# A change to a kernel

A Trainium2 kernel in Tile. Each change is traced through the code before it is run; then its result is given, and at the end why.

## The inputs

From the reference program:

~~~python
D_MODEL = 2048
BATCH = 1
SEQ = 256
DEPTH = 1
GRID_W = 64
CTX_LEN = 256
EPS = 1e-6
A_WIDTH = D_MODEL // 2
A_HEAD = 64
A_HEADS = A_WIDTH // A_HEAD
A_DECAY_RANK = 64
A_ICLR_RANK = 64
A_LN_EPS = 64e-5
B_WIDTH = D_MODEL // 2
B_HEADS = 4
B_KEY = B_WIDTH // 2
B_DK = B_KEY // B_HEADS
B_DV = B_WIDTH // B_HEADS
B_GATE_RANK = 16
B_GATE_NORM = 16.0
B_CHUNK = 64
IN_SIZES = (3 * A_WIDTH, A_WIDTH, 2 * A_DECAY_RANK, 2 * A_ICLR_RANK,
            B_KEY, B_KEY, B_WIDTH, B_WIDTH, 2 * B_GATE_RANK, D_MODEL, D_MODEL)
P_IN = 3 * A_WIDTH + A_WIDTH + 2 * A_DECAY_RANK + 2 * A_ICLR_RANK + 2 * B_KEY + 2 * B_WIDTH + 2 * B_GATE_RANK + 2 * D_MODEL
kernel_name = "hybrid_rwkv7_gla_gated_dit_layer"
_first_inputs = setup_inputs
_narrow_inputs = setup_inputs
~~~

The reference program's inputs, by name, type and shape:

~~~text
x: float32 [1, 256, 2048]
c: float32 [1, 2048]
ctx: float32 [1, 256, 2048]
c_ctx: float32 [2048]
w_mod: float32 [1, 2048, 6144]
b_mod: float32 [1, 6144]
norm_g: float32 [1, 2048]
w_in: float32 [1, 2048, 11552]
conv_w: float32 [1, 3, 3, 3072]
a_w0: float32 [1, 2, 1024]
a_w2: float32 [1, 2, 64, 1024]
a_a0: float32 [1, 2, 1024]
a_a2: float32 [1, 2, 64, 1024]
a_k_k: float32 [1, 1024]
a_k_a: float32 [1, 1024]
a_r_k: float32 [1, 16, 64]
a_lnx_g: float32 [1, 1024]
a_lnx_b: float32 [1, 1024]
b_gk_w2: float32 [1, 2, 16, 512]
b_gk_b: float32 [1, 2, 512]
b_norm_g: float32 [1, 256]
w_a: float32 [1, 1024, 2048]
w_b: float32 [1, 1024, 2048]
w_out: float32 [1, 2048, 2048]
final_g: float32 [2048]
~~~

## The kernel

This version passes the check below. Parts that the changes do not touch are left out, as marked.

~~~python
from contextlib import ExitStack
import concourse.bass as bass
import concourse.tile as tile
from concourse import mybir
from concourse.masks import make_identity
F32 = mybir.dt.float32
F32R = mybir.dt.float32r
BF = mybir.dt.bfloat16
I32 = mybir.dt.int32
AF = mybir.ActivationFunctionType
OP = mybir.AluOpType
AX = mybir.AxisListType
PSUM = bass.MemoryType.PSUM
D = 2048
P = 128
KT = D // P
C_R, C_K, C_V, C_ZA, C_LW, C_LA = 0, 1024, 2048, 3072, 4096, 4224
C_Q, C_KB, C_VB, C_ZB, C_LG, C_GA, C_GB = 4352, 4864, 5376, 6400, 7424, 7456, 9504
KDEC = 0.6065306597126334 * 0.5
PAR = {}
# ... lines 21 to 28 left out
        per = 0
# ... lines 30 to 58 left out
class Claim:
    def __init__(self, group, shape, name, *deps):
        self.group, self.shape, self.name, self.deps = group, shape, name, deps
class Issue:
# ... lines 63 to 67 left out
        self.at, self.rd, self.rings, self.free_at, self.tracks = {}, {}, {}, {}, []
# ... lines 69 to 77 left out
    def box(ap):
        st, n = ap.ap[0]
        p0, c0 = divmod(ap.offset, st) if st else (0, ap.offset)
# ... lines 81 to 150 left out
    def tile(self, pool, shape, dt, name, tag, bufs):
        r = self.rings.setdefault((pool.name, tag), [])
        x = pool.tile(shape, dt, name=name, tag=tag, bufs=bufs)
        if len(r) >= bufs:
            self.free_at[x.tensor.name] = self.rd.get(r[-bufs], 0.0)
        r.append(x.tensor.name)
        return x
    def keep(self, x):
        self.kept[x.tensor.name] = {}
        return x
    def bank(self, group):
# ... lines 162 to 170 left out
    def rel(self, x):
        nm = x.tensor.name
        b = self.bank_of.pop(nm)
        self.busy.discard(b)
        self.bank_free[b] = self.rd.get(nm, 0.0)
    def spawn(self, prio, gen, name=""):
        self.n += 1
        tr = [prio, self.n, gen, None, name, 0.0, None]
        self.tracks.append(tr)
        self.tracks.sort(key=lambda x: (x[0]() if callable(x[0]) else x[0], x[1]))
        self.step(tr, None)
# ... lines 182 to 249 left out
        self.__dict__.update(iss=iss, eng=eng, key=key, lazy=lazy)
# ... lines 251 to 262 left out
        self.iss, self.pool, self.name = iss, pool, pool.name
    def tile(self, shape, dt, name, tag=None, bufs=1):
        if tag is None:
            return self.pool.tile(shape, dt, name=name)
        return self.iss.tile(self.pool, shape, dt, name, tag, bufs)
# ... lines 268 to 272 left out
def hybrid_layer(tc, a, out):
    nc = tc.nc
    es = ExitStack()
    with es:
        es.enter_context(tc.manual_schedule())
        cp = es.enter_context(tc.tile_pool(name="const", bufs=1))
        ps = es.enter_context(tc.tile_pool(name="ps", bufs=1, space=PSUM))
        wp = es.enter_context(tc.tile_pool(name="w", bufs=1))
        dp = es.enter_context(tc.tile_pool(name="spill", bufs=1, space=bass.MemoryType.DRAM))
        global ISS
        iss = ISS = Issue(ps, {"acc": (0, 1, 2, 3), "pa": (4, 5, 6, 7), "gg": (4, 5, 6, 7), "st": (2,), "u1": (3,), "py": (4,),
                         "g3": (5, 6, 7), "o2": (2, 3),
                         "f4": (0, 1, 2, 3, 4, 5), "s2": (6, 7),
                         "xp": (0, 1, 2, 3, 4, 5, 7)})
        rel = iss.rel
        engs = (nc.vector, "dve"), (nc.scalar, "act"), (nc.gpsimd, "pool"), (nc.tensor, "pe"), (nc.sync, "dma")
        V, S, G, T, Q = (Eng(iss, e, k, False) for e, k in engs)
        DV, AC, PO, PE, DM = (Eng(iss, e, k, True) for e, k in engs)
        w_in = a["w_in"][0]
        w_mod = a["w_mod"][0]
        CTX, LAT, ALL = slice(0, 256), slice(256, 512), slice(0, 512)
        hes = ExitStack()
        hp = Pool(iss, hes.enter_context(tc.tile_pool(name="h", bufs=1, side="right")))
        hH = hp.tile([P, KT, 512], F32R, name="hH")
        hL = hp.tile([P, KT, 512], F32R, name="hL")
# ... lines 298 to 300 left out
        groups = [names[:4], names[4:], "c0", "c1"]
# ... lines 302 to 308 left out
        sp = Pool(iss, ses.enter_context(tc.tile_pool(name="start", bufs=1)))
# ... lines 310 to 312 left out
        def load_vec(g, col):
            st = sp.tile([P, P], F32, name="vst", tag="vst", bufs=4)
            n, c0 = 0, col
# ... lines 316 to 330 left out
        def load_x(tt):
            xt = sp.tile([P, D], F32, name="xt", tag="xt", bufs=4)
            src = a["ctx"][0] if tt < 2 else a["x"][0]
            Q.dma_start(xt, src[(tt % 2) * P:(tt % 2) * P + P, :])
            xts.append(xt)
# ... lines 336 to 338 left out
        for x in later:
            Q.dma_start(*x)
        later.clear()
        wms = []
        KGROUPS = [(k, 2) for k in range(0, KT, 2)]
        wm_order = [(P * b0, nk * P, r) for k0, nk in KGROUPS for b0 in (k0, 16 + k0) for r in range(2 * nk)]
        def load_wm():
            if len(wms) < len(wm_order):
                c0, w, r = wm_order[len(wms)]
                wm = sp.tile([P, 1024 // w, w], F32, name="wm", tag="wm", bufs=6)
                rows = P * 1024 // w
                Q.dma_start(wm, w_mod[rows * r:rows * r + rows, c0:c0 + w].rearrange("(k p) c -> p k c", p=P))
                wms.append(wm)
            if later:
                Q.dma_start(*later.pop(0))
        for tt in range(2, 4):
            load_x(tt)
        for g in groups[1:]:
            col = load_vec(g, col)
        for _ in range(6):
            load_wm()
        ident = cp.tile([P, P], F32, name="ident")
        make_identity(nc, ident)
        J = sp.tile([P, 64], F32, name="J")
        K = sp.tile([P, 64], F32, name="K")
        m_ab = cp.tile([P, 2, 2, 64], F32, name="m_ab")
        m_r = cp.tile([P, 2, 2, 64], F32, name="m_r")
        m_g = hp.tile([P, 2, 64], F32, name="m_g")
        bo = cp.tile([P, P], F32, name="bo")
        G.memset(bo, 0.0)
# ... lines 369 to 388 left out
        def vec_block(k):
            st, n, c0 = vst[k]
            pt = yield Claim("gg", [P, P], "vpt", st)
# ... lines 392 to 446 left out
        jobs = []
        state = {}
        class Job:
            def __init__(self, src, chunks, accs, mm, done, gate=None, half_gate=None, take=None, skip=False, hold=None):
                self.src, self.chunks, self.accs, self.mm, self.done = src, chunks, accs, mm, done
                self.gate, self.half_gate = gate, half_gate
                self.take, self.skip, self.hold = take, skip, hold
                self.pos, self.tiles, self.left = 0, None, 2 * len(chunks)
        halves = []
        st = {"job": None, "raws": 0}
# ... lines 457 to 476 left out
        iss.dbg = dbg
# ... lines 478 to 543 left out
        def add_cm(src, c0, which, sl, prio, fn, take=None, skip=False, bank="acc"):
# ... lines 545 to 559 left out
        DONE = set()
        xT = sp.tile([P, KT, 512], F32, name="xT")
        def norm_track():
# ... lines 563 to 567 left out
            rs = yield from rsqrt(sp, ss, [P, 4], "rx")
            for q in range(4):
                for tt in range(4):
                    iss.spawn(2, flip_track(q, tt, rs), "flip")
        def flip_track(q, tt, rs):
            x = xts[tt][:, 512 * q:512 * q + 512]
            yield DV.tensor_scalar(x, x, rs[:, tt:tt + 1], None, op0=OP.mult)
            pt = yield Claim("xp", [P, 4, P], "xpt", x)
            yield [PE.transpose(pt[:, k, :], x[:, k * P:k * P + P], ident) for k in range(4)]
            yield (AC.copy if (q + tt) % 4 else DV.tensor_copy)(xT[:, 4 * q:4 * q + 4, tt * P:tt * P + P], pt)
            rel(pt)
            DONE.add(("x", q, tt))
        def mod_track():
            yield lambda: "cs" in DONE
            n = 0
            for k0, nk in KGROUPS:
                for b0 in (k0, 16 + k0):
                    pg = yield Claim("s2", [P, nk * P], "pg", wms[n])
                    for r in range(2 * nk):
                        wm = wms[n]
                        yield [PE.matmul(pg[32 * k:32 * k + 32, :], cs[:, 4 * r + k, :], wm[:, k, :],
                                         start=r == 0, stop=r == 2 * nk - 1) for k in range(4)]
                        load_wm()
                        n += 1
                    iss.spawn(0, mod_block(pg, b0, nk), "mod")
        def mod_block(pg, b0, nk):
            gv = sp.tile([P, nk * P], F32, name="gv", tag="gv", bufs=1)
            yield AC.copy(gv, pg)
            rel(pg)
            pt = yield Claim("s2", [P, nk, 4, 32], "pm", gv)
            yield [PE.transpose(pt[:, j].rearrange("p g m -> p (g m)"), gv[:, j * P:j * P + P], ident) for j in range(nk)]
            mv = modv[:, b0:b0 + nk, :]
            yield DV.tensor_reduce(mv, pt[:, :, :, 0:2].rearrange("p j g m -> p j m g"), axis=AX.X, op=OP.add)
            rel(pt)
            yield DV.tensor_tensor(mv, mv, vv("b_mod", b0, nk)[:, :, None].to_broadcast([P, nk, 2]), op=OP.add)
            DONE.add(("mod", b0))
        def mod_cols(group, gv, w, b0, nk):
            pm = yield Claim(group, [P, nk, 2], "pm", gv)
            yield [PE.matmul(pm[:, j, :], gv[:, j * P:j * P + P], w, start=True, stop=True) for j in range(nk)]
            yield DV.tensor_tensor(modv[:, b0:b0 + nk, :], pm, vv("b_mod", b0, nk)[:, :, None].to_broadcast([P, nk, 2]),
                                   op=OP.add)
            rel(pm)
            DONE.add(("mod", b0))
        def apply_track():
            for k0, nk in KGROUPS:
                yield lambda: ("mod", k0) in DONE and ("mod", 16 + k0) in DONE and all(("x", k0 // 4, t) in DONE for t in range(4))
                sc = sp.tile([P, 4, 2], F32, name="sc", tag="sc", bufs=2)[:, 0:nk, :]
                yield DV.scalar_tensor_tensor(sc, modv[:, 16 + k0:16 + k0 + nk, :], 1.0,
                                              vv("norm_g", k0, nk)[:, :, None].to_broadcast([P, nk, 2]),
# ... lines 617 to 674 left out
        def tg_track(acc, j, i):
# ... lines 676 to 679 left out
            rel(acc)
            yield DM.dma_start(tgs[j][i], tg)
            S_tg.n += 1
            DONE.add(("tg", j, i))
        gl = {}
        def gk_track(h, gp):
            yield lambda: "lg" in DONE and (h == 0 or ("gla1", h - 1) in DONE)
            w2p = gl["w2p"]
            for d in range(2):
                for g in range(4):
                    Q.dma_start(w2p[32 * g + 16 * d:32 * g + 16 * d + 16, d, :], a["b_gk_w2"][0, d][:, P * h:P * h + P])
            ge = gp.tile([P, 2, 512], F32, name="ge", tag="ge", bufs=1)
            gm = gp.tile([P, 2, 512], F32, name="gm", tag="gm", bufs=1)
            for d in range(2):
                pg = yield Claim("gg", [P, 512], "pgk", gl["lg"], w2p)
                yield PE.matmul(pg, w2p[:, d, :], gl["lg"], start=True, stop=True)
                b = vv("b_gk_b", 4 * d + h)
                yield AC.activation(ge[:, d, :], pg, AF.Abs, bias=b)
                yield DV.tensor_scalar(gm[:, d, :], pg, b, 0.0, op0=OP.add, op1=OP.min)
                rel(pg)
# ... lines 700 to 704 left out
        def gla_track(h, gp):
# ... lines 706 to 709 left out
            for d in range(2):
                gi = gm[:, d, :]
# ... lines 712 to 727 left out
                bt = gp.tile([P, 4], F32, name="bt", tag="bt", bufs=2)
# ... lines 729 to 778 left out
            at = gp.tile([P, 2, 64], F32, name="at", tag="at", bufs=1)
            yield DV.tensor_tensor(at, am[:, :, 0, :], am[:, :, 1, :], op=OP.add)
            ons = []
            for tt in range(2):
# ... lines 783 to 793 left out
                on = gp.tile([P, 256], F32, name="on", tag="on", bufs=2)
# ... lines 795 to 800 left out
                ons.append(on)
            DONE.add(("gla1", h))
            for j in range(2):
                yield lambda: ("b", 2 * h + j) in szs
                pT = yield Claim("gg", [P, 2, P], "pT", *ons)
                yield [PE.transpose(pT[:, tt, :], ons[tt][:, j * P:j * P + P], ident) for tt in range(2)]
# ... lines 807 to 809 left out
                rel(pT)
                yield DM.dma_start(yb[:, 2 * h + j, :], sz)
                S_sz.n += 1
# ... lines 813 to 823 stand in the diff
                yield b[i:i + n]
        def ch(ap):
# ... lines 826 to 831 stand in the diff
            wl = fp.tile([P, 2, 2, P], F32, name="wl", tag="wl", bufs=1)
            for i, nm in enumerate(("a_w2", "a_a2")):
                for hf in range(2):
                    Q.dma_start(wl[half(hf), i], a[nm][0][:, :, P * p:P * p + P].rearrange("d r c -> r d c"))
# ... lines 836 to 838 left out
            yield [PO.tensor_tensor(wL[half(d)], wl[half(d), :, d, :], wH[half(d), :, d, :], op=OP.subtract) for d in range(2)]
            def low_rank(o, i, d):
                return [PE.matmul(o, wH[:, i, d, :], low[:, i, d, :], start=True, stop=False),
                        PE.matmul(o, wL[half(d), i, :], low[half(d), i, d, :], start=False, stop=True)]
            kc = fp.tile([P, 512], F32, name="kc", tag="kc", bufs=1)
            Q.dma_start(kc, kv[p][0])
            ar = RW["ar"]
            sq = iss.tile(fp, [P, 512], F32, "sq", "t0", 2)
            yield AC.activation(sq, kc, AF.Square, scale=vv("a_k_k", p))
            pq = yield Claim("g3", [P, 512], "pq", sq)
            yield PE.matmul(pq, bo, sq, start=True, stop=True)
            rs = iss.tile(fp, [P, 512], F32, "rs", "t0", 2)
            yield [AC.activation(rs, pq, AF.Ln, bias=e12), AC.activation(rs, rs, AF.Exp, scale=-0.5)]
            rel(pq)
# ... lines 853 to 859 stand in the diff
                dr = slice(64 * d, 64 * d + 64)
                pw = yield Claim("g3", [P, 512], "pw", wL, wH)
                yield low_rank(pw, 0, d)
# ... lines 863 to 865 left out
                pal = yield Claim("g3", [P, 512], "pal", wL, wH)
                yield low_rank(pal, 1, d)
                yield DV.tensor_scalar(tw, tw, 1.0, None, op0=OP.add)
                C = iss.tile(fp, [P, 512], F32, "C", "C", 1)
                yield chunk_cumsum(C, tw, d == 1)
# ... lines 871 to 880 left out
                yield [AC.activation(inc, ch(C), AF.Exp, scale=-KDEC), AC.activation(C, C, AF.Exp, scale=KDEC)]
                t1 = iss.tile(fp, [P, 512], F32, "t1", "t2", 1)
                yield DV.scalar_tensor_tensor(t1, ta, 1.0, kn, op0=OP.add, op1=OP.mult)
                for g in range(2):
                    e4 = end[:, 4 * g:4 * g + 4]
# ... lines 886 to 911 stand in the diff
        def bv_track(p, xp, rc, rk):
            k0 = rk
            yield DV.scalar_tensor_tensor(rk, rc, vv("a_r_k", p), k0, op0=OP.mult, op1=OP.mult)
            S_rc.n += 1
            yield lambda: (p < 2 or ("post", p - 2) in DONE) and ("vc", p) in DONE
            vc = RW["vc", p]
            pb = yield Claim("g3", [P, 256], "pb", rk)
            yield PE.matmul(pb, bo, rk, start=True, stop=True)
            bv = xp.tile([P, 256], F32, name="bv", tag="bv", bufs=2)
            yield DV.tensor_tensor(bv, pb, vc[:, LAT], op=OP.mult)
            rel(pb)
            RW[p]["bv"] = bv
            DONE.add(("bv", p))
            DONE.add(("fe", p))
        def v_track(p, fp):
            yield lambda: p == 0 or ("vdone", p - 1) in DONE and ("bv", p - 1) in DONE
# ... lines 928 to 997 stand in the diff
                tm = fp.tile([P, 256], F32, name="tm", tag="tm", bufs=PAR.get("tmb", 2))
                tv = tm[hs, 0:n * j].rearrange("p (a b) -> p a b", b=j)
                yield PO.tensor_tensor(tv, M[:, j + 1:32, j:j + 1].to_broadcast([64, n, j]),
                                       M[:, j:j + 1, 0:j].to_broadcast([64, n, j]), op=OP.mult)
# ... lines 1002 to 1004 left out
            pH = yield Claim("g3", [P, 16, 32], "pH", Lin)
            hq = int(PAR.get("hq", 16))
            for u in range(0, 16, hq):
                yield [PE.matmul(pH[q, u + x, :], RW["GMo"][q, u + x, :], RW["Lin"][q, u + x, :], start=True, stop=True,
                                 tile_position=(q.start, q.start)) for x in range(hq) for q in qs]
            yield AC.copy(GMo, pH[hs])
            rel(pH)
            W = RW["Lin"].rearrange("p a b -> p (a b)").rearrange("p (i u) -> p u i", u=32)
            yield DV.transpose(W[hs].rearrange("p u i -> p i u"), M)
            pZ = yield Claim("g3", [P, 16, 32], "pZ", GMo, Lin)
            for u in range(0, 16, hq):
                yield [PE.matmul(pZ[64 * hd:64 * hd + 32, u + x, :], RW["GMo"][qs[hd], u + x, :], W[qs[hd], 16 + u + x, :],
                                 start=True, stop=True, tile_position=(qs[hd].start, 64 * hd)) for x in range(hq) for hd in range(2)]
            yield lambda: p < 2 or ("sc1", p - 2) in DONE
            for hd in range(2):
                for blk in range(2):
                    r = slice(64 * hd + 32 * blk, 64 * hd + 32 * blk + 32)
                    yield (DV.tensor_copy if hd else AC.copy)(Z[r, :, 32 * blk:32 * blk + 32], W[qs[hd], 16 * blk:16 * blk + 16, :])
                yield (DV.tensor_copy if hd else AC.copy)(Z[64 * hd:64 * hd + 32, :, 32:64], pZ[64 * hd:64 * hd + 32])
            rel(pZ)
            s["Z"] = Z
# ... lines 1026 to 1061 stand in the diff
                if i == 4:
                    pY = yield Claim("py", [P, 4, 64], "pY")
# ... lines 1064 to 1078 stand in the diff
                rel(p1)
                pU = [None, None]
                for hd in range(2):
# ... lines 1082 to 1088 stand in the diff
                yield [PE.matmul(pS[half(hd), d, :], BK[:, hd, i, d, :], UV[:, i, d, hd, :], start=True, stop=True)
                       for d, hd in DH]
                if i >= 4:
                    yield [PE.matmul(pY[half(hd), chunk(i, d) - 4, :], GMr[:, hd, i - 4, d, :], UV[:, i, d, hd, :],
                                     start=False, stop=i == 7, skip_group_check=True) for d, hd in DH]
                Sn = xp.tile([P, 2, 64], F32, name="Sn", tag="Sn", bufs=2)
                if i == 0:
                    yield [DV.tensor_scalar(Sn[:, d, :], pS[:, d, :], Dt[:, i, d:d + 1], None, op0=OP.mult) for d in range(2)]
                else:
                    yield [DV.scalar_tensor_tensor(Sn[:, d, :], pS[:, d, :], Dt[:, i, d:d + 1], SD[:, d, :],
                                                   op0=OP.mult, op1=OP.add) for d in range(2)]
                rel(pS)
# ... lines 1101 to 1107 stand in the diff
            yield DV.tensor_reduce(mu, pY, axis=AX.X, op=OP.add)
            yield DV.tensor_scalar(mu, mu, 1.0 / 64, None, op0=OP.mult)
            xc = xp.tile([P, 4, 64], F32, name="xc", tag="xc", bufs=1)
            yield DV.tensor_tensor(xc, pY, mu[:, :, None].to_broadcast([P, 4, 64]), op=OP.subtract)
            rel(pY)
            xq = xp.tile([P, 4, 64], F32, name="xq", tag="yt", bufs=1)
            DONE.add(("sc", p))
            yield AC.activation(xq, xc, AF.Square)
            var = xp.tile([P, 4], F32, name="var", tag="var", bufs=2)
            yield DV.tensor_reduce(var, xq, axis=AX.X, op=OP.add)
            yield DV.tensor_scalar(var, var, 1.0 / 64, 64e-5, op0=OP.mult, op1=OP.add)
            rl = yield from rsqrt(xp, var, [P, 4], "rl")
            yield DV.tensor_tensor(xc, xc, rl[:, :, None].to_broadcast([P, 4, 64]), op=OP.mult)
            yield lambda: ("a", p) in szs and ("fe", p) in DONE
            pt = yield Claim("g3", [P, 4, 64], "pyt", xc)
# ... lines 1123 to 1126 left out
            yield AC.activation(yt, pt.rearrange("p c t -> p (c t)"), AF.Identity, scale=vv("a_lnx_g", p),
                                bias=vv("a_lnx_b", p))
            rel(pt)
            yield DV.tensor_tensor(yt, yt, s["bv"], op=OP.add)
            yield DV.scalar_tensor_tensor(yt, yt, 0.5, sz, op0=OP.mult, op1=OP.mult)
            S_sz.n += 1
            if p < 7:
                yield DM.dma_start(ya[p], yt)
            else:
                yield from y_split(0, 7, 1, yt[:, None, :])
            DONE.add(("post", p))
        def y_split(i, k, n, y):
            H, L = mg["yH", i][:, k:k + n, :], mg["yL", i][:, k:k + n, :]
            yield AC.copy(H, y)
            yield DV.tensor_sub(L, y, H)
            for j in range(k, k + n):
                DONE.add(("y", i, j))
        NFIRST = 6
        def first_mm(ts, H, L, k0, nk, c0):
            j0 = (c0 - C_K) // P
            for k in range(nk):
                kk = k0 + k
                for j in range(H.shape[2] // P):
                    cc = slice(P * j, P * j + P)
                    yield three(ts[j0 + j], kk, False, H[:, k, cc], L[:, k, cc], hH[:, kk, :], hL[:, kk, :],
                                kk == 0, kk == KT - 1)
        def first_done(ts):
            DONE.add("first")
            for n, j in enumerate((0, 1, 3, 4, 5, 2)):
                iss.spawn(PAR.get("pkv", 8), kv_track(ts[j], j, 0), f"kv{j}")
        jobs.append(Job(w_in, [x for q in range(0, KT, 4) for x in
                               ((q, 2, C_K, 512), (q + 2, 2, C_K, 512), (q, 4, C_K + 512, 256))],
                        [Claim("f4", [P, 512], "acc") for _ in range(NFIRST)], first_mm, first_done,
                        gate=lambda: hready[0] > 1, half_gate=lambda k: lambda: hready[0] >= k))
        def evac(fn, key):
            def g(acc):
                yield fn(acc)
                rel(acc)
                DONE.add(key)
            return g
        def low_track(acc, i):
            t = pools["gla"].tile([P, 512], F32, name="lo", tag="ge", bufs=1)
            yield AC.activation(t, acc, AF.Tanh) if i == 0 else AC.copy(t, acc)
            rel(acc)
            for d in range(2):
                dr = slice(64 * d, 64 * d + 64)
                yield AC.copy(low[dr, i, d, :], t[dr])
                yield DV.tensor_sub(low[64 - 64 * d:128 - 64 * d, i, d, :], t[dr], low[dr, i, d, :])
            DONE.add(("low", i))
        add_cm(w_in, C_LW, "h", ALL, 5, lambda acc: low_track(acc, 0), bank="s2")
        add_cm(w_in, C_LA, "h", ALL, 5, lambda acc: low_track(acc, 1), bank="s2")
        def lg_track(gp):
            wg = gp.tile([P, 2, 512], F32, name="wg", tag="ge", bufs=1)[:, 0, :].rearrange("p (k c) -> p k c", c=32)
            yield DM.dma_start(wg, w_in[:, C_LG:C_LG + 32].rearrange("(k p) c -> p k c", p=P))
            pg = yield Claim("gg", [P, 512], "plg", wg)
            for k in range(0, KT, 4):
                for x in (hH, hL):
                    yield [PE.matmul(pg[32 * g:32 * g + 32, :], wg[:, k + g, :], x[:, k + g, :].bitcast(F32),
# ... lines 1185 to 1227 left out
        def gate_track():
            def load(i):
                n, k = divmod(i, KT)
                gw.append(pools["gla"].tile([P, 512], F32, name="gw", tag="gw", bufs=2))
# ... lines 1232 to 1304 left out
        OUT = [(0, 512), (512, 512), (1024, 512), (1536, 256), (1792, 256)]
        def add_out(n):
            c0, w = OUT[n]
# ... lines 1308 to 1328 left out
        def out_track(n, i, acc):
            mp = mg["p2"]
            c0, w = OUT[n]
# ... lines 1332 to 1353 left out
        lp = Pool(iss, es.enter_context(tc.tile_pool(name="hlat", bufs=1, reuse_waits="tile")))
        low = lp.tile([P, 2, 2, 512], F32R, name="low")
# ... lines 1356 to 1359 left out
        pools["com"] = Pool(iss, es.enter_context(tc.tile_pool(name="com", bufs=1, reuse_waits="tile")))
        S_kv.n = 2
        ges = ExitStack()
        gp = pools["gla"] = Pool(iss, ges.enter_context(tc.tile_pool(name="gla", bufs=1, reuse_waits="tile")))
# ... lines 1364 to 1373 left out
        gl["lg"] = gp.tile([P, 512], F32, name="lg")
        gl["ones"] = one2[:, 0:1].to_broadcast([P, 256])
        iss.spawn(3, lg_track(gp), "lg")
        for h in range(4):
            iss.spawn(3, gk_track(h, gp), f"gk{h}")
            iss.spawn(4, gla_track(h, gp), f"gla{h}")
        iss.run(lambda: all(("kv", p, j) in DONE for p in range(8) for j in range(2))
                and all(("gla", h) in DONE and ("mod", 32 + 4 * h) in DONE for h in range(4)) and "lat" in DONE)
        ges.close()
        hes.close()
        state["b0"] = iss.small
        iss.groups["acc"] = (0, 1)
        xes, fes = ExitStack(), ExitStack()
        xp = Pool(iss, xes.enter_context(tc.tile_pool(name="rwx", bufs=1, reuse_waits="tile")))
        fp = Pool(iss, fes.enter_context(tc.tile_pool(name="rwf", bufs=1, side="right", reuse_waits="tile")))
        ies = ExitStack()
# ... lines 1390 to 1396 stand in the diff
        RW["Z"] = [iss.keep(xp.tile([P, 16, 64], F32, name=f"Z{i}")) for i in range(2)]
# ... lines 1398 to 1407 stand in the diff
            iss.spawn(PAR.get("pgg", 5), gg_track(p, ip, xp), f"gg{p}")
            iss.spawn(3, inv_track(p, ip, xp), f"inv{p}")
            iss.spawn(4, mv_track(p, ip, xp), f"mv{p}")
            iss.spawn(2, sc_track(p, xp), f"sc{p}")
        iss.run(lambda: ("gg", 7) in DONE and ("fe", 7) in DONE)
        fes.close()
        if PAR:
            print("WB", iss.small - state["b0"])
        DONE.add("C")
        p1 = Pool(iss, es.enter_context(tc.tile_pool(name="mrg1", bufs=1, side="right", reuse_waits="tile")))
        mg["tgfree"] = Slots(TG)
        mg["mB"] = p1.tile([P, KT, 256], F32, name="mB")
        mg["yH", 1] = p1.tile([P, 8, 256], F32R, name="yH1")
        mg["yL", 1] = p1.tile([P, 8, 256], F32R, name="yL1")
# ... lines 1422 to 1455 left out
        mg["p0"] = Pool(iss, es.enter_context(tc.tile_pool(name="mrg0", bufs=1, side="right", reuse_waits="tile")))
# ... lines 1457 to 1467 left out
        def tail_prep():
# ... lines 1469 to 1475 left out
            for q in range(4):
# ... lines 1477 to 1479 left out
                pg = yield Claim("g3", [P, 4, P], "pgb")
# ... lines 1481 to 1523 left out
~~~

## The check

Each version is built for the chip and then run in the instruction-level simulator with its race detector on. The run must end, and the outputs must be finite and agree with the reference within bounds. A version can fail by a data race, a semaphore race, a deadlock, NaN or inf, wrong values, a read of memory that it has not written, or a refusal by the build. The simulator fills memory that was never written with NaN and refuses most reads of bytes that still belong to an earlier tile. Tile gives a tile its slot at its first write; tiles of one tag take their slots in the order in which the code first writes them, while other ready work may be reordered; a deadlock over slots is found when the kernel is built.

## Change 1, to the kernel above

~~~diff
--- before.py
+++ after.py
@@ -813,11 +813,6 @@
             DONE.add(("gla", h))
         def chunk(i, d):
             return i if d == 0 else (3 - i if i < 4 else 11 - i)
-        def keys(o, bk, rhs, hd, r, c):
-            if hd == 0:
-                return [PE.matmul(o, bk[r, c].rearrange("p a b -> p (a b)"), rhs, start=True, stop=True)]
-            return [PE.matmul(o[0:64], bk[r, c, 1, :], rhs, start=True, stop=True),
-                    PE.matmul(o[64:128], bk[r, c, 0, :], rhs, start=True, stop=True)]
         def pieces(b, n):
             n = int(n)
             for i in range(0, len(b), n):
@@ -826,6 +821,8 @@
             return ap.rearrange("p (c t) -> p c t", t=64)
         def half(hd):
             return slice(64 * hd, 64 * hd + 64)
+        def rows(p):
+            return half(p % 2), half(1 - p % 2)
         RW = {}
         def fe_track(p, fp, xp):
             yield lambda: p == 0 or ("feat", p - 1) in DONE
@@ -853,7 +850,7 @@
             kn = fp.tile([P, 512], F32, name="kn", tag="kn", bufs=1)
             yield DV.scalar_tensor_tensor(kn, kc, vv("a_k_k", p), rs, op0=OP.mult, op1=OP.mult)
             Dt = xp.tile([P, 8, 2], F32, name="Dt", tag="Dt", bufs=3)
-            yield lambda: p == 0 or ("gg", p - 1) in DONE and ("bv", p - 1) in DONE
+            yield lambda: p == 0 or all((x, p - 1) in DONE for x in ("gg", "bt", "bv"))
             k0 = fp.tile([P, 256], F32, name="k0", tag="k0", bufs=1)
             bks, exps = [], []
             for d in range(2):
@@ -886,26 +883,28 @@
                     yield DV.tensor_copy(Dt[:, 4 * g:4 * g + 4, d], e4 if d == 0 else e4[:, ::-1])
                 bk = iss.tile(fp, [P, 8, 2, 64], F32, "bk", "bk", 2)
                 yield AC.activation(ta, ta, AF.Identity, scale=kah[:, p:p + 1], bias=kai[:, p:p + 1])
-                bo_ = bk[:, :, 0, :] if d == 0 else bk[:, :, 0, ::-1]
+                xb = p % 2
+                bo_ = bk[:, :, xb, :] if d == 0 else bk[:, :, xb, ::-1]
                 yield DV.scalar_tensor_tensor(bo_, ch(t1), -0.5, ch(C), op0=OP.mult, op1=OP.mult)
                 kd = iss.tile(fp, [P, 512], F32, "kd", "t1", 2)
                 yield DV.tensor_tensor(kd, kc, ta, op=OP.mult)
-                yield DV.tensor_tensor(bk[:, :, 1, :], ch(kd), ch(C), op=OP.mult)
+                yield DV.tensor_tensor(bk[:, :, 1 - xb, :], ch(kd), ch(C), op=OP.mult)
                 if d == 0:
                     yield AC.copy(k0, kd[:, LAT])
                 else:
                     yield DV.tensor_tensor(k0, k0, kd[:, LAT], op=OP.add)
                 bks.append(bk)
                 exps.append((inc, exc))
+                iss.spawn(PAR.get("pbt", 5), bt_track(p, d, bk), "bt")
             yield lambda: p == 0 or ("gg", p - 1) in DONE and ("aq", p - 1) in DONE
             kn8 = kn.rearrange("p (h i t) -> p i h t", h=2, t=64)
             for d in range(2):
-                ao = ar[d][:, :, 0:3:2, :] if d == 0 else ar[d][:, ::-1, 0:3:2, ::-1]
+                ao = ar[:, d, :, 0:2, :] if d == 0 else ar[:, d, ::-1, 0:2, ::-1]
                 yield DV.tensor_tensor(ao, kn8, exps[d][1].rearrange("p (h i) t -> p i h t", h=2), op=OP.mult)
             yield lambda: p in rcs
             rc = rcs[p]
             for d in range(2):
-                yield DV.tensor_tensor(ar[d][:, :, 3, :] if d == 0 else ar[d][:, ::-1, 3, :], ch(rc), exps[d][0][:, 4:8, :], op=OP.mult)
+                yield DV.tensor_tensor(ar[:, d, :, 2, :] if d == 0 else ar[:, d, ::-1, 2, :], ch(rc), exps[d][0][:, 4:8, :], op=OP.mult)
             RW.setdefault(p, {}).update(ar=ar, bks=bks, Dt=Dt)
             DONE.add(("feat", p))
             iss.spawn(PAR.get("pbv", 4), bv_track(p, xp, rc, k0), "bv")
@@ -928,70 +927,80 @@
             vc = RW["vc", p] = fp.tile([P, 512], F32, name="vc", tag="vc", bufs=1)
             yield DM.dma_start(vc, kv[p][1])
             DONE.add(("vc", p))
+        def past(p, i):
+            return lambda: p < 2 or ("st", p - 2, i) in DONE
+        def bt_track(p, d, bk):
+            BK = RW["BK"][p % 2]
+            for g in range(2):
+                yield past(p, 4 * g + 3)
+                pt = yield Claim("g3", [P, 4, P], "pbt", bk)
+                yield [PE.transpose(pt[:, n, :], bk[:, 4 * g + n].rearrange("p a b -> p (a b)"), ident) for n in range(4)]
+                o = BK[:, :, 4 * g:4 * g + 4, d, :].rearrange("p h i c -> p i h c")
+                yield AC.copy(o if d == 0 else o[:, ::-1], pt.rearrange("p n (h c) -> p n h c", h=2))
+                rel(pt)
+            DONE.add(("bt", p) if ("bt", p, 1 - d) in DONE else ("bt", p, d))
         def gg_track(p, fp, xp):
             yield lambda: ("feat", p) in DONE
             s = RW[p]
             ar, bks = s["ar"], s["bks"]
             GM, GMr, BK = s["GM"], s["GMr"], s["BK"] = tuple(RW[n][p % 2] for n in ("GM", "GMr", "BK"))
-            def past(i):
-                return lambda: p < 2 or ("st", p - 2, i) in DONE
-            left = [12]
+            left = [6]
             def done():
                 left[0] -= 1
                 if not left[0]:
                     DONE.add(("gg", p))
-            def ev_c(pg, hd, i2):
-                yield DV.tensor_tensor(GM[:, hd, 2 * i2:2 * i2 + 2], pg[:, :, :, 0, :],
-                                       m_ab[:, hd, None].to_broadcast([P, 2, 2, 64]), op=OP.mult)
-                yield AC.copy(BK[:, hd, 2 * i2:2 * i2 + 2], pg[:, :, :, 1, :])
+            def mask(m):
+                return m[:, p % 2, None].to_broadcast([P, 2, 2, 64])
+            def ev_c(pg, i2):
+                for hd in range(2):
+                    yield DV.tensor_tensor(GM[:, hd, 2 * i2:2 * i2 + 2], pg[:, hd], mask(m_ab), op=OP.mult)
                 rel(pg)
                 done()
-            def ev_l(pg, hd, i):
-                yield DV.tensor_tensor(GM[:, hd, 4 + i], pg[:, :, 1, :], m_ab[:, hd], op=OP.mult)
-                yield DV.tensor_tensor(GMr[:, hd, i], pg[:, :, 2, :], m_r[:, hd], op=OP.mult)
-                yield AC.copy(BK[:, hd, 4 + i], pg[:, :, 0, :])
+            def ev_l(pg, i):
+                yield DV.tensor_tensor(GM[:, :, 4 + i], pg[:, :, :, 0, :], mask(m_ab), op=OP.mult)
+                yield DV.tensor_tensor(GMr[:, :, i], pg[:, :, :, 1, :], mask(m_r), op=OP.mult)
                 rel(pg)
                 done()
             for i2 in range(2):
-                yield past(2 * i2 + 1)
+                yield past(p, 2 * i2 + 1)
+                pg = yield Claim("g3", [P, 2, 2, 2, 64], "pgc", *bks, ar)
+                b = []
                 for hd in range(2):
                     r = half(hd)
-                    pg = yield Claim("g3", [P, 2, 2, 2, 64], "pgc", *bks, *ar)
-                    b = []
                     for ii in range(2):
                         for d in range(2):
-                            c = chunk(2 * i2 + ii, d)
-                            b += keys(pg[:, ii, d], bks[d], ar[d][r, 2 * i2 + ii, 0:2, :], hd, r, c)
-                    yield from pieces(b, PAR.get("gq", 99))
-                    iss.spawn(3, ev_c(pg, hd, i2), "evc")
+                            bk = bks[d][r, chunk(2 * i2 + ii, d)]
+                            b += [PE.matmul(pg[half(x), hd, ii, d, :], bk[:, x, :], ar[r, d, 2 * i2 + ii, 0, :], start=True, stop=True)
+                                  for x in range(2)]
+                yield from pieces(b, PAR.get("gq", 99))
+                iss.spawn(3, ev_c(pg, i2), "evc")
             for i in range(4):
-                yield past(4 + i)
+                yield past(p, 4 + i)
+                pg = yield Claim("g3", [P, 2, 2, 2, 64], "pgl", *bks, ar)
+                b = []
                 for hd in range(2):
                     r = half(hd)
-                    pg = yield Claim("g3", [P, 2, 3, 64], "pgl", *bks, *ar)
-                    b = []
-                    for d in range(2):
-                        c = chunk(4 + i, d)
-                        b += keys(pg[:, d], bks[d], ar[d][r, i, 1:4, :], hd, r, c)
-                    yield from pieces(b, PAR.get("gq", 99))
-                    iss.spawn(3, ev_l(pg, hd, i), "evl")
+                    b += [PE.matmul(pg[:, hd, d], bks[d][r, chunk(4 + i, d)].rearrange("p a b -> p (a b)"), ar[r, d, i, 1:3, :],
+                                    start=True, stop=True) for d in range(2)]
+                yield from pieces(b, PAR.get("gq", 99))
+                iss.spawn(3, ev_l(pg, i), "evl")
         def inv_track(p, fp, xp):
             yield lambda: ("gg", p) in DONE and (p < 2 or ("gi", p - 2) in DONE)
             s = RW[p]
             GM, Z = s["GM"], RW["Z"][p % 2]
-            h0 = 64 * (p % 2)
+            h0 = u0 = 64 * (p % 2)
             hs = slice(h0, h0 + 64)
             qs = [slice(h0 + 32 * hd, h0 + 32 * hd + 32) for hd in range(2)]
             Lin, M, GMo = (RW[n][hs] for n in ("Lin", "M", "GMo"))
             for hd in range(2):
                 for blk in range(2):
-                    r = slice(64 * hd + 32 * blk, 64 * hd + 32 * blk + 32)
+                    r = slice(u0 + 32 * blk, u0 + 32 * blk + 32)
                     cc = slice(32 * blk, 32 * blk + 32)
                     yield AC.copy(RW["Lin"][qs[hd]].rearrange("p t u -> p u t")[:, 16 * blk:16 * blk + 16, :],
                                   GM[r, hd, :, :, cc].rearrange("p i d t -> p (i d) t"))
             yield DV.transpose(M.rearrange("p i c -> p (i c)"), Lin.rearrange("p t u -> p (t u)"))
             for hd in range(2):
-                yield AC.copy(RW["GMo"][qs[hd]], GM[64 * hd:64 * hd + 32, hd, :, :, 32:64].rearrange("p i d t -> p (i d) t"))
+                yield AC.copy(RW["GMo"][qs[hd]], GM[u0:u0 + 32, hd, :, :, 32:64].rearrange("p i d t -> p (i d) t"))
             iss.spawn(3, aq_track(p, xp), "aq")
             for j in range(1, 31):
                 n = 31 - j
@@ -1026,36 +1035,36 @@
             DONE.add(("gi", p))
         def aq_track(p, xp):
             s = RW[p]
-            ar, GM = s["ar"], s["GM"]
-            rq = s["rq"] = xp.tile([P, 2, 4, 64], F32, name="rq", tag="rq", bufs=2)
-            for d in range(2):
-                yield DM.dma_start(rq[:, d], ar[d][:, :, 3, :])
-                for hd in range(2):
-                    for g in range(2):
-                        yield DM.dma_start(GM[half(hd), hd, 4 * g:4 * g + 4, d, :], ar[d][half(hd), :, 2 * g, :])
+            ar, GM, rq = s["ar"], s["GM"], RW["rq"]
+            us = rows(p)[0]
+            for hd in range(2):
+                for g in range(2):
+                    for d in range(2):
+                        yield DM.dma_start(GM[us, hd, 4 * g:4 * g + 4, d, :], ar[half(hd), d, :, g, :])
+                yield DM.dma_start(rq[us, :, :, hd, :], ar[half(hd), :, :, 2, :])
             DONE.add(("aq", p))
         def mv_track(p, fp, xp):
             yield lambda: ("vc", p) in DONE
             UV, vc = RW["UV"], RW["vc", p]
+            vs = rows(p)[1]
             for g in range(2):
                 yield lambda: p == 0 or ("st", p - 1, 4 * g + 3) in DONE
                 pV = yield Claim("g3", [P, 2, 2, 64], "pV", vc)
                 yield [PE.transpose(pV[:, x].rearrange("p h v -> p (h v)"), vc[:, 256 * g + P * x:256 * g + P * x + P], ident)
                        for x in range(2)]
-                for hd in range(2):
-                    q = half(1 - hd)
-                    for par in range(2):
-                        i0, i1 = 4 * g + par, 4 * g + 3 - par
-                        yield AC.copy(UV[q, i0:i0 + 3:2, 0, hd, :], pV[half(par), :, hd, :])
-                        yield AC.copy(UV[q, i1 - 2:i1 + 1:2, 1, hd, :], pV[half(par), ::-1, hd, :])
+                for par in range(2):
+                    i0, i1 = 4 * g + par, 4 * g + 3 - par
+                    yield AC.copy(UV[vs, i0:i0 + 3:2, 0], pV[half(par)])
+                    yield AC.copy(UV[vs, i1 - 2:i1 + 1:2, 1], pV[half(par), ::-1])
                 rel(pV)
             DONE.add(("vdone", p))
             DONE.add(("mv", p))
         def sc_track(p, xp):
-            yield lambda: ("gi", p) in DONE and ("aq", p) in DONE and ("mv", p) in DONE and (p == 0 or ("sc", p - 1) in DONE)
+            yield lambda: all((x, p) in DONE for x in ("gi", "aq", "mv", "bt")) and (p == 0 or ("sc", p - 1) in DONE)
             s = RW[p]
-            rq, Dt, GM, GMr, BK, Z = (s[x] for x in ("rq", "Dt", "GM", "GMr", "BK", "Z"))
-            UV = RW["UV"]
+            Dt, GM, GMr, BK, Z = (s[x] for x in ("Dt", "GM", "GMr", "BK", "Z"))
+            UV, rq = RW["UV"], RW["rq"]
+            us, vs = rows(p)
             DH = [(d, hd) for d in range(2) for hd in range(2)]
             pY = Sc = None
             for i in range(8):
@@ -1064,15 +1073,15 @@
                     yield PE.matmul(pY.rearrange("p c v -> p (c v)"), zb[:, 0:P], zb, start=True, stop=False,
                                     skip_group_check=True)
                 p1 = yield Claim("st", [P, 2, 64], "p1", *(UV[:, i, :, hd, :] for hd in range(2)))
-                kr = [slice(0, P) if i else half(1 - hd) for hd in range(2)]
-                b = [PE.matmul(p1[half(hd), d, :], GM[kr[hd], hd, i, d, :], UV[kr[hd], i, d, hd, :], start=True, stop=True)
+                kr = slice(0, P) if i else vs
+                b = [PE.matmul(p1[half(hd), d, :], GM[kr, hd, i, d, :], UV[kr, i, d, hd, :], start=True, stop=True)
                      for d, hd in DH]
                 if i > 0:
                     SD = xp.tile([P, 2, 64], F32, name="SD", tag="SD", bufs=1)
                     b += [AC.activation(SD[:, d, :], Sc[:, d, :], AF.Copy, scale=Dt[:, i, d:d + 1]) for d in range(2)]
                 yield b
                 if i >= 4:
-                    yield [PE.matmul(pY[half(hd), chunk(i, d) - 4, :], rq[half(hd), d, i - 4, :], UV[half(hd), i, d, hd, :],
+                    yield [PE.matmul(pY[half(hd), chunk(i, d) - 4, :], rq[us, d, i - 4, hd, :], UV[us, i, d, hd, :],
                                      start=False, stop=False, skip_group_check=True) for d, hd in DH]
                 R = xp.tile([P, 2, 64], F32, name="R", tag="R", bufs=1)
                 yield AC.copy(R, p1)
@@ -1082,7 +1091,7 @@
                     pU[hd] = yield Claim(("st", "u1")[hd], [P, 2, 64], f"pU{hd}", R)
                 yield [PE.matmul(pU[hd][half(hd), d, :], Z[half(hd), 2 * i + d, :], R[half(hd), d, :], start=True, stop=True)
                        for d, hd in DH]
-                yield [(DV.tensor_copy if hd else AC.copy)(UV[half(hd), i, :, hd, :], pU[hd][half(hd)]) for hd in range(2)]
+                yield [(DV.tensor_copy if hd else AC.copy)(UV[us, i, :, hd, :], pU[hd][half(hd)]) for hd in range(2)]
                 rel(pU[0])
                 rel(pU[1])
                 pS = yield Claim("st", [P, 2, 64], "pSs", *(UV[:, i, :, hd, :] for hd in range(2)))
@@ -1101,7 +1110,7 @@
                 Sc = Sn
                 DONE.add(("st", p, i))
                 if i < 7:
-                    yield [(AC.copy if hd else DV.tensor_copy)(UV[half(hd), i + 1, :, hd, :], Sn[half(hd)]) for hd in range(2)]
+                    yield [(AC.copy if hd else DV.tensor_copy)(UV[us, i + 1, :, hd, :], Sn[half(hd)]) for hd in range(2)]
             DONE.add(("sc1", p))
             yield lambda: p == 0 or ("post", p - 1) in DONE
             mu = xp.tile([P, 4], F32, name="mu", tag="mu", bufs=2)
@@ -1390,7 +1399,8 @@
         ip = Pool(iss, ies.enter_context(tc.tile_pool(name="rwi", bufs=1, reuse_waits="tile")))
         for n, sh in (("Lin", [P, 32, 32]), ("M", [P, 32, 32]), ("GMo", [P, 16, 32])):
             RW[n] = iss.keep(ip.tile(sh, F32, name=n))
-        ar = RW["ar"] = [iss.keep(xp.tile([P, 4, 4, 64], F32, name=f"ar{d}")) for d in range(2)]
+        RW["ar"] = iss.keep(xp.tile([P, 2, 4, 3, 64], F32, name="ar"))
+        RW["rq"] = iss.keep(xp.tile([P, 2, 4, 2, 64], F32, name="rq"))
         for n, sh in (("GM", [P, 2, 8, 2, 64]), ("BK", [P, 2, 8, 2, 64]), ("GMr", [P, 2, 4, 2, 64])):
             RW[n] = [iss.keep(xp.tile(sh, F32, name=f"{n}{i}")) for i in range(2)]
         RW["UV"] = iss.keep(xp.tile([P, 8, 2, 2, 64], F32, name="UV"))
@@ -1398,10 +1408,6 @@
         for z in RW["Z"]:
             for q in (32, 96):
                 G.memset(z[q:q + 32, :, 0:32], 0.0)
-        for d in range(2):
-            for hd in range(2):
-                r = half(hd)
-                G.tensor_copy(ar[d][r, :, 1, :], ident[r, None, 64 * hd:64 * hd + 64].to_broadcast([64, 4, 64]))
         for p in range(8):
             iss.spawn(PAR.get("pfe", 3.5), fe_track(p, fp, xp), f"fe{p}")
             iss.spawn(3, v_track(p, ip), f"v{p}")
~~~

### Trace

1. Hunks in order.
- `keys` removed; `rows(p)` added, giving `us = half(p % 2)`, `vs = half(1 - p % 2)`.
- `fe_track`: gate gains `"bt"`; the b and k columns of `bk` swap with `xb`; `bt_track` spawned; `ar` becomes one tile `[P, 2, 4, 3, 64]`, slots 0 (a ctx), 1 (a latent), 2 (r).
- `bt_track`: PE transposes of `bk` into a `g3` claim (banks 5 to 7), ACT copy into `BK[p % 2]`.
- `gg_track`: one claim `[P, 2, 2, 2, 64]` holds both heads; 6 evacuations; mask chosen by `p % 2`.
- `inv_track`: reads `GM` rows from `u0`.
- `aq_track`: DMAs into `GM[us]` and a single kept `rq`.
- `mv_track`, `sc_track`: `UV` rows by parity; `sc` waits on `"bt"`.
- Setup: `ar`, `rq` allocated; identity fill of `ar` removed.

2. Removed fill and new names. The identity slot only fed the `BK` transpose, now done by `bt_track`. Slots 0 and 1 come from `ar[:, d, :, 0:2, :]`, slot 2 from `ar[:, d, :, 2, :]`, all before `("feat", p)`. `rq[us]` is written for both `hd` before `("aq", p)` and read only as `rq[us, ...]`. `UV[vs]` is written by `mv_track`: `par` 0, 1 give steps 0, 2 and 1, 3 for d=0, steps 1, 3 and 0, 2 for d=1. At i=0 `kr = vs` skips the unwritten state rows. No unwritten byte is read in these lines.

3. Does the layout agree with the old one? Old `keys`: hd 0 gave rows 0:64 = b, hd 1 gave rows 64:128 = b, so b sat at `half(hd)` and the mask index named the half holding b. Now column `xb` of `bk` is b, output row half x comes from column x, so b sits at `half(p % 2)` = `us`, and `mask` uses `m[:, p % 2]`. `u0 = 64 * (p % 2)` equals `us.start`. U goes to `UV[us]`, V to `UV[vs]`; these agree.

4. `bt_track` order. `pt[:, n, :]` has partitions (x, t), columns (h, c); `o` is `p i h c`. For d=1, g=0, chunk n goes to step 3-n, and `chunk(i, 1) = 3 - i`; g=1, chunk 4+n goes to step 7-n, and `11 - (7 - n) = 4 + n`. Both match. `past(p, 4 * g + 3)` holds the copy until `sc(p - 2)` has issued its `BK` reads up to steps 3 and 7. First finisher adds `("bt", p, d)`, second adds `("bt", p)`. `bt(p)` needs `st(p - 2)`, which needs only `bt(p - 2)`; no cycle. The `bk` ring of 2 is reused only after the new gate on `("bt", p - 1)`.

5. Can single `rq` be overwritten early? `aq(p + 1)` writes the other row half. `aq(p + 2)` follows `gg(p + 2)`, whose last `past(p, 4 + i)` needs `("st", p, 7)`, added after the last `rq` read. That line closes it. Likewise `Sn` copies into `UV[us]` for step i+1 stop at i=6, and `mv(p + 1)` writes those same rows only after `("st", p, 4 * g + 3)`: g=0 touches steps 0 to 3 while `sc(p)` works on 4 to 7.

6. Sizes. `pgc`, `pgl`: 2·2·2·64·4 = 2048 bytes, one bank. `pbt`: 4·128·4 = 2048 bytes. `left = [6]` is 2 + 4. SBUF per partition in `rwx`: `ar` 8192 to 6144 bytes; `rq` 2 × 2048 to 4096. Net use shrinks by 2048 bytes.

7. Who writes one `pgc` bank? For p=0, i2=0, the list `b` holds 16 matmuls. hd=0: `bks[d][0:64]` and `ar[0:64]` into `pg[half(x), 0, ii, d, :]`, columns 0 to 255. hd=1: operands from partitions 64:128 into columns 256 to 511. The Trainium skill, "TensorE: Matmul & The Clock Gate", states that the tile row follows the operands' start partition and that matmuls in distinct row groups run concurrently. So hd=0 is row tile 0 and hd=1 row tile 64. With x = 0 and 1, both heads cover partitions 0 to 127: the same bank, all four quadrants.

8. Is anything between them? Matmul 8 writes `pg[64:128, 0, 1, 1]` from rows 0:64; matmul 9 writes `pg[0:64, 1, 0, 0]` from rows 64:128; matmul 7 wrote partitions 0:64 from rows 0:64, and matmul 10 writes 64:128 from rows 64:128. They are neighbours on the PE queue, in one piece when `gq` is 99. The regions are disjoint in columns, so no data dependency links them, and two TensorE instructions get queue order only. Matmuls start and end in order, yet they overlap in between. The Trainium skill, "PSUM — Partial Sum Buffer", says writes from different row tiles to one bank must be synchronised by software, and that such a pair in one bank and quadrant raised the collision error at 4 or more fp32 columns; these write 64.

9. What separated them before? The old code put `pg = yield Claim(...)` inside `for hd`, so each row tile had its own PSUM tile, as `pU[hd]` in banks 2 and 3 still has. Moving the claim outside the `hd` loop removed that. `pgl` repeats it: `pg[:, 0, 1]` from rows 0:64 is followed directly by `pg[:, 1, 0]` from rows 64:128, each on 128 partitions, 128 columns. This recurs 6 times for each p from 0 to 7. The internals of `Issue` are left out; the printed lines show no wait.

10. Remaining PE places. In `sc_track`, `p1` at i=0 and the `rq` matmuls into `pY` now all read one row half, so the row tile is common within each group. The `rq` matmuls (64 rows) and `GMr` matmuls (128 rows) into bank 4 are separated by the `R`, `pU` and `UV` chain. `bt_track` transposes use all 128 rows; ACT reads `pt` after them through the data dependency. In `ev_c` and `ev_l` only DVE reads the bank, with one PSUM input each.

11. Operand legality. `AC.copy(UV[vs, ...], pV[half(par)])` starts at partitions 0 or 64, with three free dims. The `rq` DMA takes partitions from dim 0 with 256-byte runs. DVE inputs `pg` and mask start at partition 0. The reversed chunk step in `o[:, ::-1]` is on a free dim, within the row.

12. Weighing. Indices, masks and gates agree, so values would match absent a collision. The fault is in steps 7 to 9: two row tiles write the same bank and quadrants back to back with no semaphore, first at p=0, i2=0 in `gg_track`, on every schedule. The forecast is a PSUM bank conflict flagged as a race; a refusal by the builder for the same cause is possible but less likely.

Verdict before the run: it fails with a data race (chance of passing: 17 in 100).

### Result

The version failed with a data race.

~~~text
PsumBankConflict: PSUM bank conflict (core 0): PE WRITE(pgc_6435) and the earlier PE WRITE(pgc_6435) both use PSUM bank 5, partitions 0-31, and nothing orders them: the earlier instruction is PE instruction #3433 and engine PE is only synchronized with PE instructions through #3385. PSUM collision: two Tensor Engine matmuls from different row tiles (stationary operands at SBUF partitions 0 and 64, tiling mode 64x64) write the same PSUM bank quadrant (partitions 0-63 and 0-63) without ordering. The PE array runs different row tiles of one tiling mode concurrently; on trn2 this is NRT error 1004 (PSUM_COLLISION) at 4 or more fp32 columns per matmul and silently wrong sums at 1-2 columns.
Prior Instruction I-6442 :  PE Matmult out=[dt.float32@pgc_6435_set+192:[[512, 64], [1, 64]]] in=[dt.float32@ar_5889_set+960:[[1536, 64], [1, 64]], dt.float32@bk_6336_set+256:[[1024, 64], [1, 64]]] start_tensor_calc=True stop_tensor_calc=True tile_size=(64, 64) tile_position=(0, 0) 
Current Instruction I-6444 :  PE Matmult out=[dt.float32@pgc_6435_set+256:[[512, 64], [1, 64]]] in=[dt.float32@ar_5889_set+98304:[[1536, 64], [1, 64]], dt.float32@bk_6242_set+65536:[[1024, 64], [1, 64]]] start_tensor_calc=True stop_tensor_calc=True tile_size=(64, 64) tile_position=(64, 0) 
~~~

## Trying a fix

Steps 7 to 9 found it: I-6442 is hd=0, ii=1, d=1, x=0 (offset 192); I-6444 is hd=1, ii=0, d=0, x=0 (offset 256). Both name partitions 0-31 of bank 5. Each head needs its own claim, in pgl as well as pgc.

~~~diff
--- before.py
+++ after.py
@@ -945,5 +945,5 @@
             ar, bks = s["ar"], s["bks"]
             GM, GMr, BK = s["GM"], s["GMr"], s["BK"] = tuple(RW[n][p % 2] for n in ("GM", "GMr", "BK"))
-            left = [6]
+            left = [12]
             def done():
                 left[0] -= 1
@@ -952,37 +952,35 @@
             def mask(m):
                 return m[:, p % 2, None].to_broadcast([P, 2, 2, 64])
-            def ev_c(pg, i2):
-                for hd in range(2):
-                    yield DV.tensor_tensor(GM[:, hd, 2 * i2:2 * i2 + 2], pg[:, hd], mask(m_ab), op=OP.mult)
+            def ev_c(pg, hd, i2):
+                yield DV.tensor_tensor(GM[:, hd, 2 * i2:2 * i2 + 2], pg, mask(m_ab), op=OP.mult)
                 rel(pg)
                 done()
-            def ev_l(pg, i):
-                yield DV.tensor_tensor(GM[:, :, 4 + i], pg[:, :, :, 0, :], mask(m_ab), op=OP.mult)
-                yield DV.tensor_tensor(GMr[:, :, i], pg[:, :, :, 1, :], mask(m_r), op=OP.mult)
+            def ev_l(pg, hd, i):
+                yield DV.tensor_tensor(GM[:, hd, 4 + i], pg[:, :, 0, :], m_ab[:, p % 2], op=OP.mult)
+                yield DV.tensor_tensor(GMr[:, hd, i], pg[:, :, 1, :], m_r[:, p % 2], op=OP.mult)
                 rel(pg)
                 done()
             for i2 in range(2):
                 yield past(p, 2 * i2 + 1)
-                pg = yield Claim("g3", [P, 2, 2, 2, 64], "pgc", *bks, ar)
-                b = []
                 for hd in range(2):
                     r = half(hd)
+                    pg = yield Claim("g3", [P, 2, 2, 64], "pgc", *bks, ar)
+                    b = []
                     for ii in range(2):
                         for d in range(2):
                             bk = bks[d][r, chunk(2 * i2 + ii, d)]
-                            b += [PE.matmul(pg[half(x), hd, ii, d, :], bk[:, x, :], ar[r, d, 2 * i2 + ii, 0, :], start=True, stop=True)
+                            b += [PE.matmul(pg[half(x), ii, d, :], bk[:, x, :], ar[r, d, 2 * i2 + ii, 0, :], start=True, stop=True)
                                   for x in range(2)]
-                yield from pieces(b, PAR.get("gq", 99))
-                iss.spawn(3, ev_c(pg, i2), "evc")
+                    yield from pieces(b, PAR.get("gq", 99))
+                    iss.spawn(3, ev_c(pg, hd, i2), "evc")
             for i in range(4):
                 yield past(p, 4 + i)
-                pg = yield Claim("g3", [P, 2, 2, 2, 64], "pgl", *bks, ar)
-                b = []
                 for hd in range(2):
                     r = half(hd)
-                    b += [PE.matmul(pg[:, hd, d], bks[d][r, chunk(4 + i, d)].rearrange("p a b -> p (a b)"), ar[r, d, i, 1:3, :],
-                                    start=True, stop=True) for d in range(2)]
-                yield from pieces(b, PAR.get("gq", 99))
-                iss.spawn(3, ev_l(pg, i), "evl")
+                    pg = yield Claim("g3", [P, 2, 2, 64], "pgl", *bks, ar)
+                    b = [PE.matmul(pg[:, d], bks[d][r, chunk(4 + i, d)].rearrange("p a b -> p (a b)"), ar[r, d, i, 1:3, :],
+                                   start=True, stop=True) for d in range(2)]
+                    yield from pieces(b, PAR.get("gq", 99))
+                    iss.spawn(3, ev_l(pg, hd, i), "evl")
         def inv_track(p, fp, xp):
             yield lambda: ("gg", p) in DONE and (p < 2 or ("gi", p - 2) in DONE)
@@ -1416,5 +1414,5 @@
             iss.spawn(4, mv_track(p, ip, xp), f"mv{p}")
             iss.spawn(2, sc_track(p, xp), f"sc{p}")
-        iss.run(lambda: ("gg", 7) in DONE and ("fe", 7) in DONE)
+        iss.run(lambda: all((x, 7) in DONE for x in ("gg", "bt", "fe")))
         fes.close()
         if PAR:
~~~

Each claim now receives one row tile, and a bank changes head only after its DVE evacuation. The count is 2·2 + 4·2 = 12, with 1024 bytes per claim. A second slip is closed too: `fes.close()` could likely precede the last `bk` reads, so the run now waits for `("bt", 7)`, whose last `past` gate is step 7 of p=5. Left-out scheduling and values masked by the collision remain the main risk. Chance of passing: 80 in 100.

The patched version passed the check.

The pass confirms that one claim per head for `pgc` and `pgl` removes the reported conflict; the patched version was not run on a chip. It cures the fault and gives up sharing one bank between heads: 12 evacuations replace 6. The `("bt", 7)` wait guesses at left-out scheduling; no run tested it, or the `pgl` split, alone. The printed lines show no further place to mend.

## Why change 1 failed

The rule is in the Trainium skill, "PSUM — Partial Sum Buffer": software must synchronise different row tiles that write one bank, and such a pair in one bank and quadrant raised error 1004 at 4 or more fp32 columns. A chip would meet the fault too, since these matmuls write 64 columns each. In the earlier kernel the claim stood inside `for hd`, so each head had its own PSUM tile.

The trace in hindsight. Steps 7 to 9 decided it.

Step 9 rested on the left-out internals of `Issue`. The message settles that nothing ordered the reported pair and that the build did not refuse the kernel.

The second site named in step 9, `pgl` shared by both heads, was not reported: the message names `pgc` alone, and a conflict in `pgl` was never seen in a run. The patched version claims `pgl` per head.

The patched version keeps the change's layout, `bt_track`, the single `rq` and the `UV` rows. Its pass therefore supports steps 2 to 5, and step 12's statement that values would match absent a collision. Step 4 is wrong that `st(p - 2)` needs only `bt(p - 2)`: `sc_track` also waits for `gi`, `aq` and `mv` of its own p and for `("sc", p - 1)`. None of these leads back to `bt(p)`, so there is still no cycle. The chain in step 10 separates the `rq` matmuls of a step from the `GMr` matmuls of that step, but not the `GMr` matmuls from the `rq` matmuls of the next step. Those get queue order only; they use 128 and 64 rows, so they are not two row tiles of one tiling mode.

The trace did not ask whether `fes.close()` could come before the last `bk` reads; the patched version waits for them, so its pass leaves open whether that hazard was real.

To carry over. When a change packs matmuls into one PSUM tile or moves a PSUM claim out of a loop, list the start partition and row count of every writer's operands. Writers from different row tiles of one tiling mode into one bank and quadrant need PSUM tiles in separate banks, or a wait or an explicit drain between them, even when their columns are disjoint.
